# A change to a kernel

A Trainium2 kernel in raw Bass for eight cores. Each change is traced through the code before it is run; then its result is given, and at the end why.

## The inputs

From the reference program:

~~~python
D_MODEL = 2048
BATCH = 8
SEQ = 2048
DEPTH = 1
HEAD_DIM = 64
MIX_WIDTH = D_MODEL
DIFF_WIDTH = MIX_WIDTH // 2
DIFF_HEADS = DIFF_WIDTH // (2 * HEAD_DIM)
SWA_WIDTH = MIX_WIDTH - DIFF_WIDTH
SWA_Q_HEADS = SWA_WIDTH // HEAD_DIM
SWA_KV_HEADS = SWA_Q_HEADS // 4
SWA_GROUP = SWA_Q_HEADS // SWA_KV_HEADS
WINDOW = 128
Q_BLOCK = 128
D_FF = -(-8 * D_MODEL // (3 * 256)) * 256
RMS_EPS = 1e-5
DIFF_Q_COLS = DIFF_HEADS * 2 * HEAD_DIM
DIFF_K_COLS = DIFF_HEADS * 2 * HEAD_DIM
DIFF_V_COLS = DIFF_HEADS * 2 * HEAD_DIM
SWA_Q_COLS = SWA_Q_HEADS * HEAD_DIM
SWA_K_COLS = SWA_KV_HEADS * HEAD_DIM
SWA_V_COLS = SWA_KV_HEADS * HEAD_DIM
IN_COLS = DIFF_Q_COLS + DIFF_K_COLS + DIFF_V_COLS + SWA_Q_COLS + SWA_K_COLS + SWA_V_COLS
def setup_inputs(seed: int = 0) -> dict:
    key = jax.random.key(seed)
    ks = jax.random.split(key, 16)
    f32 = jnp.float32
    nrm = lambda k, shape, s: jax.random.normal(k, shape, f32) * s
    return {
        "x": nrm(ks[0], (BATCH, SEQ, D_MODEL), 1.0),
        "attn_norm_w": 1.0 + nrm(ks[1], (DEPTH, D_MODEL), 0.02),
        "w_in": nrm(ks[2], (DEPTH, D_MODEL, IN_COLS), D_MODEL ** -0.5),
        "lambda_q1": nrm(ks[3], (DEPTH, HEAD_DIM), 0.1),
        "lambda_k1": nrm(ks[4], (DEPTH, HEAD_DIM), 0.1),
        "lambda_q2": nrm(ks[5], (DEPTH, HEAD_DIM), 0.1),
        "lambda_k2": nrm(ks[6], (DEPTH, HEAD_DIM), 0.1),
        "subln_w": 1.0 + nrm(ks[7], (DEPTH, 2 * HEAD_DIM), 0.02),
        "sinks": nrm(ks[8], (DEPTH, SWA_Q_HEADS), 0.5),
        "w_out": nrm(ks[9], (DEPTH, MIX_WIDTH, D_MODEL), MIX_WIDTH ** -0.5),
        "ffn_norm_w": 1.0 + nrm(ks[10], (DEPTH, D_MODEL), 0.02),
        "w_gate": nrm(ks[11], (DEPTH, D_MODEL, D_FF), D_MODEL ** -0.5),
        "w_up": nrm(ks[12], (DEPTH, D_MODEL, D_FF), D_MODEL ** -0.5),
        "w_down": nrm(ks[13], (DEPTH, D_FF, D_MODEL), D_FF ** -0.5),
        "final_norm_w": 1.0 + nrm(ks[14], (D_MODEL,), 0.02),
    }
~~~

## The kernel

This version passes the check below. Parts that the changes do not touch are left out, as marked.

~~~python
import math
from dataclasses import dataclass, field
import numpy as np
import concourse.bass as bass
import concourse.mybir as mybir
from concourse.bass_utils import run_bass_kernel_spmd
F32 = mybir.dt.float32
BF16 = mybir.dt.bfloat16
AF = mybir.ActivationFunctionType
ALU = mybir.AluOpType
AX = mybir.AxisListType
S = 2048
D = 2048
NK = 16
GT = 512
EPS = 1e-5
LAMBDA_INIT = 0.8 - 0.6 * math.exp(-0.3 * 0)
SLOPE_D = [2.0 ** (-8.0 * (h + 1) / 8) for h in range(8)]
SLOPE_S = [2.0 ** (-8.0 * (h + 1) / 16) for h in range(16)]
NSLOT = 5
NOBF = 3
LAG = 2
THIRDS = [(0, 15), (15, 30), (30, 44)]
SPANS = [(t, 0, GT) for _ in range(2) for t in range(4)] + [(0, 0, GT), (1, 0, GT), (2, 0, GT), (3, 0, 256), (3, 256, GT)]
NSPAN = len(SPANS)
UNITS = ([("d", h) for h in range(7, 1, -1)] + [("w", c, i) for c in range(2) for i in range(4)]
         + [("d", 1), ("d", 0)])
KBUF = [0, 1, 0, 1, 0, 1] + [0] * 4 + [1] * 4 + [0, 1]
VBUF = [0, 0, 1, 1, 0, 0] + [1] * 8 + [0, 0]
VSET = {4: 2, 6: 4, 14: 3}
def heads_of(u):
    return [u[1], u[1]] if u[0] == "d" else [8 * u[1] + u[2], 8 * u[1] + 4 + u[2]]
def chunk_of(u):
    return u[1] if u[0] == "d" else 8 + 4 * u[1] + u[2]
def qk_columns():
    cols = [np.arange(128) + h * 128 for h in range(8)]
    cols += [np.arange(128) + 1024 + h * 128 for h in range(8)]
    for c in range(2):
        for i in range(4):
            a, b = 8 * c + i, 8 * c + 4 + i
            cols.append(np.concatenate([np.arange(64) + 3072 + a * 64, np.arange(64) + 3072 + b * 64]))
    cols += [np.arange(128) + 4096 + c * 128 for c in range(2)]
    return cols
def v_columns():
    cols = [np.concatenate([np.arange(128) + 2048 + h * 128 for h in (a, a - 1)]) for a in (7, 5, 3, 1)]
    return cols + [np.arange(256) + 4352]
def out_rows():
    rows = [np.arange(1024)]
    for c in range(2):
        for i in range(4):
            for hd in (8 * c + i, 8 * c + 4 + i):
                rows.append(1024 + hd * 64 + np.arange(64))
    return np.concatenate(rows)
# ... lines 54 to 77 left out
BIAS_G = [(h, dd) for h in range(7, 1, -1) for dd in range(-3, 13)]
BIAS_D = [(0, h, d) for h in (1, 0) for d in range(5)] + [(1, h, d) for h in range(16) for d in range(2)]
BIAS_AT = {("g",) + b: n for n, b in enumerate(BIAS_G)}
BIAS_AT.update({b: len(BIAS_G) + n for n, b in enumerate(BIAS_D)})
NBIAS = len(BIAS_AT)
def far(h, d):
    return d > 0 and SLOPE_D[h] * (128 * (d - 1) + 1) > 124.0
def items_of(u, g, job):
    T0 = 4 * g
    out = []
# ... lines 88 to 118 left out
class Plan:
# ... lines 120 to 123 left out
        self.jobs = []
# ... lines 125 to 135 left out
    def step(self, *s):
        self.steps.append(s)
    def bank(self):
        b = self.banks[self.turn % len(self.banks)]
        self.turn += 1
        return b
    def piece(self, *p):
        self.pieces.append(p)
        self.piece_last.append(-1)
        r = len(self.pieces) - 1
        slot = r if r <= NSLOT else (r - 1) % NSLOT
        self.slot.append(slot)
        self.slot_turn.append(self.slot[:r].count(slot) + 1)
        return r
    def follower(self, r):
        return None if r == NSLOT else r + NSLOT + (1 if r < NSLOT else 0)
    def begin(self, grp):
        n = len(self.groups)
        self.groups.append(grp)
        grp.bank = self.bank()
        grp.first = any(self.piece_last[r] < 0 for r in grp.pieces)
        kind = {"o": "x2", "d": "x2"}.get(grp.kind, grp.kind)
        self.empty[kind] += 1
        grp.seq = self.empty[kind]
        for r in grp.pieces:
            self.piece_last[r] = n
        return n
    def projections(self, units):
# ... lines 164 to 177 left out
        return out
    def whole(self, grp, empty=True):
        n = self.begin(grp)
        self.step("mm", n, 0, grp.count)
        if empty:
            self.step("ev", n)
        self.release(n)
        return n
    def release(self, n):
        for r in self.groups[n].pieces:
            if r in self.final and self.final[r] == id(self.groups[n]):
                if self.follower(r) is not None:
                    self.step("ld", self.follower(r))
    def stretch(self, groups):
        assert not self.rest
        self.rest = groups
        for grp in groups:
            for r in grp.pieces:
                self.final[r] = id(grp)
    def fill(self, cost):
        self.owed += cost
        while self.rest and self.owed >= 0.5:
            grp = self.rest[0]
            if self.done == 0:
                self.current = self.begin(grp)
                self.turned = 0
            k = min(grp.count - self.done, max(1, int(self.owed / grp.cost + 0.5)))
            ripe = [t for t in self.transposes if t[0] > 0]
            if ripe and self.turned < 2:
                at = grp.count * (2 + self.turned) // 4
                if self.done < at:
                    k = min(k, at - self.done)
                else:
                    self.transposes.remove(ripe[0])
                    self.step("tr", ripe[0][1], self.other_bank(grp.bank))
                    self.turned += 1
            self.step("mm", self.current, self.done, self.done + k)
            self.owed -= k * grp.cost
            self.done += k
            if self.done == grp.count:
                self.rest.pop(0)
                self.done = 0
                self.step("ev", self.current)
                self.release(self.current)
                self.after_group()
    def other_bank(self, b):
        return self.bank() if len(self.banks) > 2 else 1 - b
    def all_transposes(self):
        for t in self.transposes:
            self.step("tr", t[1], self.bank())
        self.transposes = []
    def after_group(self):
        for f in self.hooks:
            f()
    def flush(self):
        self.fill(1e6)
        self.owed = 0.0
    def run_jobs(self, jobs, reserve):
        lists = []
        for (n, g) in jobs:
            j = len(self.jobs)
            its = items_of(UNITS[n], g, j)
            first = len(self.items) + sum(len(x) for x in lists)
            lists.append(its)
            self.jobs.append((n, g, first, first + len(its) - 1))
        total = sum(len(x) for x in lists)
        work = sum((grp.count - (self.done if i == 0 else 0)) * grp.cost for i, grp in enumerate(self.rest))
        each = max(0.0, work - reserve * len(jobs)) / total
        boundary = min(reserve, work / len(jobs))
        for its in lists:
            for it in its:
                self.items.append(it)
                i = len(self.items) - 1
                self.step("qk", i)
                if i >= 1 and self.items[i - 1].masks:
                    self.step("mk", i - 1)
                self.fill(each / 2)
# ... lines 255 to 259 left out
    def pv(self, i, boundary):
        if self.items[i].first:
            self.fill(boundary)
        self.step("pv", i)
        if self.items[i].last:
            j = self.items[i].job
            self.step("f1", j)
            self.half_done.append(j)
            self.due.append([1, j])
    def rest_of_output(self):
        while self.half_done:
            self.step("f1b", self.half_done.pop(0))
    def later(self):
        for t in self.transposes:
            t[0] += 1
        for d in list(self.due):
            d[0] -= 1
            if d[0] < 0:
                self.due.remove(d)
                assert len(self.transposes) < NOBF
                self.step("f2", d[1])
                self.transposes.append([0, d[1]])
    def drain(self, last_masks=True):
        n = len(self.items)
        if self.items[n - 1].masks:
            self.step("mk", n - 1)
        for i in range(n - LAG, n):
            self.fill(3)
            self.later()
            self.pv(i, 6)
            self.fill(3)
            self.rest_of_output()
        for _ in range(3):
            self.fill(3)
            self.later()
    def build(self):
# ... lines 296 to 301 left out
        self.banks, self.turn = [0, 1], 0
        nu = len(UNITS)
        for s in range(nu - 2):
            self.stretch(self.projections([s + 1]))
            self.run_jobs([(s, g) for g in range(4)], 12 if UNITS[s][0] == "d" else 6)
            self.flush()
        p = self.projections([nu - 1])
# ... lines 309 to 315 left out
        self.flush()
        self.step("xa")
        self.outproj_a(nu)
        self.outproj_b()
        self.ffn(0)
        self.ffn(1)
    def opening(self):
        q, k = self.piece("wi", UNITS[0][1]), self.piece("wi", 8 + UNITS[0][1])
        v = [[self.piece("wv", a, half) for half in range(2)] for a in range(2)]
        for r in range(NSLOT + 1):
            self.step("ld", r)
        waiting = []
        for tg in range(4):
            gq, gk = Dense("q", UNITS[0][1], tg, [q]), Dense("k", 8 + UNITS[0][1], tg, [k])
            gv = [Dense("v", a, 2 * tg + i, v[a], 2 * a, count=32, cost=0.5) for a in range(2) for i in range(2)]
            if tg == 3:
                for grp in (gq, gk, gv[1], gv[3]):
                    for r in grp.pieces:
                        self.final[r] = id(grp)
            self.step("x", tg, 0)
            for n in waiting[:2]:
                self.step("ev", n)
            self.step("x", tg, 1)
            for n in waiting[2:]:
                self.step("ev", n)
            if tg == 0:
                waiting = [self.begin(gq), self.begin(gk)]
                for i in range(NK):
                    for n in waiting:
                        self.step("mm", n, i, i + 1)
                self.step("S", tg, self.bank())
                waiting.append(self.whole(gv[0], False))
                self.step("B", tg, self.bank())
                waiting += [self.whole(x, False) for x in gv[1:]]
            else:
                self.step("S", tg, self.bank())
                waiting = [self.whole(gq, False)]
                self.step("B", tg, self.bank())
                waiting += [self.whole(x, False) for x in [gk] + gv]
        for n in waiting:
            self.step("ev", n)
    def outproj_a(self, nu):
        while self.due:
            self.later()
        groups = []
        for d in range(NK):
            r = self.piece("wo", d)
            groups += [Dense("o", d, tg, [r], sid=4 + tg) for tg in range(2)]
        for grp in groups:
            for r in grp.pieces:
                self.final[r] = id(grp)
        self.hooks = [self.square_last]
        self.sums = []
        self.rest = groups[:12]
        self.all_transposes()
        self.run_jobs([(nu - 1, 3)], 12)
        self.drain()
        self.flush()
        self.banks = list(range(8))
        self.rest = groups[12:]
        for _ in range(3):
            self.fill(8)
            self.later()
        self.flush()
        self.step("xb")
        self.sums_out()
        self.hooks = []
        assert not self.transposes and not self.due
    def square_last(self):
        grp = self.groups[-1]
        self.step("sq", grp.sid, grp.a)
        self.sums_out()
        if grp.a:
            self.sums.append((grp.sid, grp.a))
    def sums_out(self):
        while self.sums:
            self.step("ac", *self.sums.pop(0))
    def outproj_b(self):
        groups = []
        for d in range(NK):
            r = self.piece("wo", d)
            groups += [Dense("o", d, tg, [r], sid=4 + tg) for tg in (2, 3)]
        self.stretch(groups)
        h2 = [(tg, k) for tg in (0, 1) for k in range(NK)]
        for n in range(32):
            self.fill(16)
            self.square_last()
            if n in (1, 2):
                self.step("S", 4 + n - 1, self.bank())
            if n in (3, 4):
                self.step("B", 4 + n - 3, self.bank())
            for _ in range(2):
                if n >= 4 and h2 and (h2[0][0] == 0 or n >= 5):
                    self.step("h2", *h2.pop(0))
            if n >= 3:
# ... lines 411 to 413 left out
    def ffn(self, half):
        tgs = (2 * half, 2 * half + 1)
        n = 0
        h2 = [(tg, k) for k in range(NK) for tg in (2, 3)] if half == 0 else []
        fo = [(8 + tg, d) for d in range(NK) for tg in (0, 1)] if half == 1 else []
        sid = 6 if half == 0 else 8
        for j in range(3):
# ... lines 421 to 423 left out
        for t, (f0, f1) in enumerate(THIRDS):
            for f in range(f0, f1):
                for kind in ("g", "u"):
# ... lines 427 to 430 left out
                    for grp in pair:
                        self.whole(grp)
                        count += 1
                        if count in (2, 3):
                            self.step("S", sid + count - 2, self.bank())
                        if count in (5, 6):
                            self.step("B", sid + count - 5, self.bank())
                        if count > 6 and h2:
                            self.step("h2", *h2.pop(0))
                            if len(h2) >= 3:
                                self.step("rl", 32 - len(h2) + 2)
                        if count > 6 and fo:
                            self.step("fo", *fo.pop(0))
                            if len(fo) % 2 == 0:
                                self.step("xr", 15 - len(fo) // 2)
                if half == 1 and t == 2 and f % 2:
                    self.step("lw", (f - f0) // 2)
            self.sums = []
            if half == 1 and t == 2:
                self.last_third()
                break
            for d in range(NK):
                r = self.piece("wd", d, t)
                pair = [Dense("d", d, tg, [r], count=f1 - f0, k0=t, sid=8 + tg) for tg in tgs]
                self.final[r] = id(pair[1])
                for grp in pair:
                    self.whole(grp)
                    if t == 2:
                        self.square_last()
            self.sums_out()
    def last_third(self):
        for d in range(7, NK):
            self.step("lw", d)
        fo = []
        for sid in range(10, NSPAN):
            tg, c0, c1 = SPANS[sid]
            for d in range(NK):
                self.whole(Dense("d", d, tg, [], count=14, k0=2, cols=(c0, c1), sid=sid))
                self.square_last()
                if sid > 10 and d == 1:
                    self.step("S", sid - 1, self.bank())
                if sid > 10 and d == 3:
                    self.step("B", sid - 1, self.bank())
                    fo += [(sid - 1, x) for x in range(NK)]
                if fo:
                    self.step("fo", *fo.pop(0))
                if fo and sid == 12:
                    self.step("fo", *fo.pop(0))
            self.sums_out()
        for f in fo:
            self.step("fo", *f)
        self.step("S", NSPAN - 1, self.bank())
        self.step("B", NSPAN - 1, self.bank())
        for d in range(NK):
            self.step("fo", NSPAN - 1, d)
def build_nc():
    nc = bass.Bass("TRN2", target_bir_lowering=False)
    PE, ACT, DVE, POOL, SP = nc.tensor, nc.scalar, nc.vector, nc.gpsimd, nc.sync
    plan = Plan()
    steps, groups, items, jobs, pieces = plan.steps, plan.groups, plan.items, plan.jobs, plan.pieces
    def din(name, shape):
        return nc.dram_tensor(name, shape, F32, kind="ExternalInput").ap()
# ... lines 493 to 500 left out
    out = nc.dram_tensor("out", [D, S], F32, kind="ExternalOutput").ap()
    x2s = nc.dram_tensor("x2s", [32, 128, GT], F32, kind="Internal").ap()
# ... lines 503 to 509 left out
    def at(name, shape, dt, offset):
        return nc.alloc_sbuf_tensor_at(name, shape, dt, offset=offset)
    hT = at("hT", [128, NK, S], BF16, at_a)
    X2 = at("X2", [128, NK, 1024], F32, at_a)
    stage = [at(f"stage{i}", [128, NK, GT], F32, at_b + i * 32768) for i in range(2)]
    OB = at("OB", [128, NK, S], BF16, at_b)
# ... lines 516 to 528 left out
    XS = at("XS", [128, 8, GT], F32, at_c + 16384)
    RS = at("RS", [128, 3, GT], F32, at_c + 39424)
# ... lines 531 to 534 left out
    def const(name, shape, dt):
        n = 2 if dt == BF16 else 4
        for q in shape[1:]:
            n *= q
        t = at(name, shape, dt, place["at"])
        place["at"] += (n + 31) // 32 * 32
        return t
# ... lines 542 to 568 left out
    ps = nc.alloc_psum_tensor("ps", [128, 8, GT], F32)
    def sem(name):
        return nc.alloc_semaphore(name)
    s_set_pool, s_set_dve, s_set_act = sem("s_set_pool"), sem("s_set_dve"), sem("s_set_act")
    s_par = sem("s_par")
    s_x = [[sem(f"s_x{i}{q}") for q in range(4)] for i in range(2)]
    s_w = [sem(f"s_w{i}") for i in range(NSLOT + 1)]
# ... lines 576 to 583 left out
    s_qk = sem("s_qk")
# ... lines 585 to 589 left out
    s_vev = sem("s_vev")
    s_exp = sem("s_exp")
    s_oT = sem("s_oT")
    s_sil = sem("s_sil")
# ... lines 594 to 598 left out
    s_dch = sem("s_dch")
    s_fr = sem("s_fr")
    s_vq = sem("s_vq")
    s_obf = sem("s_obf")
# ... lines 603 to 608 left out
    s_von = sem("s_von")
    exp_end, mk_end, diff_seq = [], [], {}
    ne = nm = 0
    for it in items:
        e = []
        for m in range(2):
            ne += len(it.exps)
            e.append(ne)
        exp_end.append(e)
        nm += 1 if it.masks else 0
        mk_end.append(nm)
    for j, (n, g, a, b) in enumerate(jobs):
        if UNITS[n][0] == "d":
            diff_seq[j] = len(diff_seq) + 1
    ac_done = [15, 30, 45, 60, 90, 90, 120, 120, 150, 150, 165, 180, 195]
    n_sum = {"q": s_qke, "k": s_qke, "v": s_vev, "o": s_x2, "d": s_x2, "g": s_sil, "u": s_glu}
    seq = {"q": 0, "v": 0, "o": 0, "g": 0, "u": 0}
    qk_ready, v_ready, x2_at = {}, {}, {}
    for s in steps:
        if s[0] == "ev":
# ... lines 629 to 632 left out
            if kind == "q":
                qk_ready[grp.kind, grp.a, grp.tg] = grp.seq
            if grp.kind == "o" or grp.kind == "d" and grp.k0 == 2:
                x2_at[grp.sid, grp.a] = grp.seq
            if kind == "v":
                v_ready[grp.a, grp.tg] = grp.seq
    last_of = {}
    for i, it in enumerate(items):
        for (kt, q, col) in it.blocks:
            last_of[it.job, q] = i
    def q_row(u):
        return u[1] if u[0] == "d" else 16 + 4 * u[1] + u[2]
    def k_row(u):
        return 8 + u[1] if u[0] == "d" else 24 + u[1]
    def v_set(u):
        return (7 - u[1]) // 2 if u[0] == "d" else 4
    def v_block(n, kt, m):
        u = UNITS[n]
        if u[0] == "d":
            return Vd[VBUF[n]][:, kt, 1 - u[1] % 2, :]
        return Vs[:, kt, 2 * u[1] + m, :]
    def pv_place(n, m, q):
        if UNITS[n][0] == "w":
            return 5 + m, q * 66
        return (5 + m, q * 130) if q < 3 else (7, m * 130)
    def tile_of(tg, d, c0=0, c1=GT):
        return X2[:, d, tg % 2 * GT + c0:tg % 2 * GT + c1]
    def acc_of(sid):
        tg, c0, c1 = SPANS[sid]
        return acc_in[tg % 2][:] if sid < 4 else rbc[:, 2 + tg % 2, c0:c1]
    def rbc_of(sid):
        tg, c0, c1 = SPANS[sid]
        return rbc[:, tg if sid < 4 else tg % 2, c0:c1]
    def kept(d, f):
        return OB[:, d % 8 * 2 + f // 7, d // 8 * 1024 + f % 7 * 128:d // 8 * 1024 + (f % 7 + 1) * 128]
    def score_bank(i, m):
        return 2 + (2 * i + m) % 3
    def slot(r):
        s = plan.slot[r]
        return wr[:, s, :] if s < NSLOT else wx[:]
    def pe_program():
        freed = [None] * 8
        st = {"tr": 0, "x2": 0, "glu": 0, "third": -1}
        def take(b, sem_, value):
            if freed[b] is not None:
                PE.wait_ge(*freed[b])
            freed[b] = (sem_, value)
        def inputs(n, grp, i):
            if grp.kind == "q" and grp.unit == 0:
                PE.wait_ge(s_hT, grp.tg * 16 + i + 1)
            if grp.kind == "o" and i == 0 and grp.a == 0 and grp.tg % 2 == 0:
                PE.wait_ge(s_oT, st["tr"])
            if grp.kind == "g" and i == 0 and grp.a == 0:
                PE.wait_ge(s_h2, 16 * (grp.tg + 1) if grp.tg < 2 else 64)
            if grp.kind == "d" and i == 0 and st["third"] != (grp.tg // 2, grp.k0):
                PE.wait_ge(s_glu, st["glu"] - 2)
            if grp.kind == "d" and i == grp.count - 1 and st["third"] != (grp.tg // 2, grp.k0):
                PE.wait_ge(s_glu, st["glu"])
                st["third"] = (grp.tg // 2, grp.k0)
        def dense(n, a, b):
            grp = groups[n]
            if a == 0:
                take(grp.bank, n_sum[grp.kind], grp.seq)
                if not grp.pieces and grp.sid == 10:
                    PE.wait_ge(s_wl[grp.a], 32)
                if grp.first:
                    for r in grp.pieces:
                        PE.wait_ge(s_w[plan.slot[r]], 16 * plan.slot_turn[r])
            for i in range(a, b):
                inputs(n, grp, i)
                w = slot(grp.pieces[i // 8 % 2 if grp.kind == "v" else 0]) if grp.pieces else None
                if grp.kind == "v":
                    j, k = i // 16, i % 16
                    t = (2 * grp.tg + j) * 128
                    ins = PE.matmul(out=ps[:, grp.bank, j * 256:(j + 1) * 256], lhsT=hT[:, k, t:t + 128],
                                    rhs=w[:, k % 8 * 256:(k % 8 + 1) * 256], start=(i == 0), stop=(k == 15),
                                    skip_group_check=True)
                else:
                    rhs = {"q": hT, "k": hT, "d": act}.get(grp.kind, OB)
                    c = (grp.tg % 2 if grp.kind == "d" else grp.tg) * GT
                    c0, c1 = grp.cols
                    ins = PE.matmul(out=ps[:, grp.bank, c0:c1],
                                    lhsT=w[:, i * 128:(i + 1) * 128] if grp.pieces else kept(grp.a, i),
                                    rhs=rhs[:, i, c + c0:c + c1], start=(i == 0), stop=(i == grp.count - 1))
                if i == grp.count - 1:
                    ins.then_inc(s_dg, 1)
            if grp.kind == "u" and b == grp.count:
                st["glu"] += 1
        def scores(i):
            it = items[i]
            n, g, first, last = jobs[it.job]
            u = UNITS[n]
            if it.first:
                PE.wait_ge(s_qke, max(qk_ready["q", q_row(u), g], qk_ready["k", k_row(u), g]))
            for m in range(2):
                take(score_bank(i, m), s_exp, exp_end[i][m])
            for x, (kt, q0, nq, col) in enumerate(it.mms):
                for m in range(2):
                    r = slice(m * 64, (m + 1) * 64)
                    c = (4 * g + q0) * 128
                    ins = PE.matmul(out=ps[:, score_bank(i, m), col:col + nq * 128],
                                    lhsT=Kb[KBUF[n]][r, kt * 128:(kt + 1) * 128],
                                    rhs=Qb[n % 2][r, c:c + nq * 128], start=True, stop=True)
                    if x == len(it.mms) - 1:
                        ins.then_inc(s_qk, 1)
        def values(i):
            it = items[i]
            n, g, first, last = jobs[it.job]
            u = UNITS[n]
            if it.first:
                for b in ((5, 6, 7) if u[0] == "d" else (5, 6)):
                    take(b, s_fr, it.job + 1)
                PE.wait_ge(s_vev, v_ready[v_set(u), 2 * g + 1])
                st["opened"] = set()
                if u[0] == "w":
                    PE.wait_ge(s_von, 3)
            if it.masks:
                PE.wait_ge(s_msk, mk_end[i])
            else:
                PE.wait_ge(s_exp, exp_end[i][1])
            for x, (kt, q, col) in enumerate(it.blocks):
                for m in range(2):
                    b, c = pv_place(n, m, q)
                    v = v_block(n, kt, m)
                    w = 130 if u[0] == "d" else 66
                    ins = PE.matmul(out=ps[:, b, c:c + w], lhsT=pT[:, i % 3, m, col:col + 128], rhs=v,
                                    start=b not in st["opened"], stop=last_of[it.job, q] == i, skip_group_check=True)
                    st["opened"].add(b)
            ins.then_inc(s_pv, 1)
        def transposes(j, b):
            n = jobs[j][0]
            st["tr"] += 1
            take(b, s_oT, st["tr"])
            if UNITS[n][0] == "d":
                PE.wait_ge(s_obf, diff_seq[j])
            else:
                PE.wait_ge(s_fr, j + 1)
            tp = ps[:, b, 0:256].bitcast(BF16)
            for q in range(4):
                ins = PE.transpose(out=tp[:, q * 128:(q + 1) * 128], in_=obf[:, j % NOBF, q, :], identity=ident[:])
            ins.then_inc(s_tr, 1)
        def sums(sid, b):
            acc = acc_of(sid)
            n = (SPANS[sid][2] - SPANS[sid][1]) // 128
            take(b, s_v, sid + 1)
            PE.wait_ge(s_ac, ac_done[sid])
            for j in range(n):
                ins = PE.matmul(out=ps[:, b, j:j + 1], lhsT=acc[:, j * 128:(j + 1) * 128], rhs=ones[:, 0:1],
                                start=(j == 0), stop=True, skip_group_check=True)
            ins.then_inc(s_S, 1)
        def spread(sid, b):
            take(b, s_rb, sid + 1)
            PE.wait_ge(s_rs, sid + 1)
            for j in range((SPANS[sid][2] - SPANS[sid][1]) // 128):
                ins = PE.matmul(out=ps[:, b, j * 128:(j + 1) * 128],
                                lhsT=rst[:, sid, j:j + 1].broadcast_to([128, 128]), rhs=identf[:],
                                start=(j == 0), stop=True, skip_group_check=True)
            ins.then_inc(s_B, 1)
        PE.wait_ge(s_set_pool, 12)
        PE.wait_ge(s_von, 2)
        for s in steps:
            if s[0] == "mm":
                dense(*s[1:])
            elif s[0] == "qk":
                scores(s[1])
            elif s[0] == "pv":
                values(s[1])
            elif s[0] == "tr":
                transposes(*s[1:])
            elif s[0] == "S":
                sums(*s[1:])
            elif s[0] == "B":
                spread(*s[1:])
    def act_program():
        st = {"e": 0, "ring": 0, "tr": 0}
        def exps(i):
            it = items[i]
            if i == 0:
                ACT.wait_ge(s_ac, 60)
            if i >= 3:
                ACT.wait_ge(s_pv, i - 2)
            for m in range(2):
                ACT.wait_ge(s_qk, 2 * i + m + 1)
                for (col, nc_, b) in it.exps:
                    ACT.activation(out=pT[:, i % 3, m, col:col + nc_], in_=ps[:, score_bank(i, m), col:col + nc_],
                                   func=AF.Exp, scale=0.125, bias=bias[:, b[m]:b[m] + 1]).then_inc(s_exp, 1)
        def square(sid, k, src):
            if k == 0:
                if sid >= 2:
                    ACT.wait_ge(s_S, min(sid - 1, 10))
                dst = acc_of(sid)
            else:
# ... lines 825 to 831 left out
        def empty(n):
            grp = groups[n]
            if grp.kind == "v":
                ACT.wait_ge(s_dg, n + 1)
                if grp.a < 2:
                    ACT.wait_ge(s_rs, grp.tg // 2 + 1)
                for j in range(2):
                    t = 2 * grp.tg + j
                    src = ps[:, grp.bank, j * 256:(j + 1) * 256]
                    if grp.a < 4:
                        dst, src = Vd[VBUF[grp.unit]][:, t, :, 0:128], src.rearrange("p (h e) -> p h e", h=2)
                    else:
                        dst, src = Vs[:, t, :, 0:64], src.rearrange("p (h e) -> p h e", h=4)
                    ins = ACT.activation(out=dst, in_=src, func=AF.Copy, scale=rst[:, t // 4, t % 4:t % 4 + 1])
                ins.then_inc(s_vev, 1)
            elif grp.kind == "g":
                ACT.wait_ge(s_dg, n + 1)
                if grp.seq > 2:
                    ACT.wait_ge(s_glu, grp.seq - 2)
                ACT.activation(out=sg[:, (grp.seq - 1) % 2, :], in_=ps[:, grp.bank, :],
                               func=AF.Silu).then_inc(s_sil, 1)
        def output(j, b):
            n, g, first, last = jobs[j]
            st["tr"] += 1
            ACT.wait_ge(s_tr, st["tr"])
            ACT.activation(out=OB[:, chunk_of(UNITS[n]), g * GT:(g + 1) * GT], in_=ps[:, b, 0:256].bitcast(BF16),
                           func=AF.Copy).then_inc(s_oT, 1)
        def constants():
            ACT.wait_ge(s_set_dve, 4)
            ACT.activation(out=lsm[:, 2:4], in_=lsm[:, 0:2], func=AF.Exp).then_inc(s_set_act, 1)
            ACT.wait_ge(s_set_pool, 12)
            for h in range(16):
                ACT.activation(out=sinkp[:, h:h + 1], in_=Td[:, 0:1], func=AF.Exp, scale=SLOPE_S[h],
                               bias=sinkbc[:, h:h + 1]).then_inc(s_set_act, 1)
        for s in steps:
            if s[0] == "x":
                for k in range(8 * s[2], 8 * s[2] + 8):
                    if k % 4 == 0:
                        ACT.wait_ge(s_x[s[1] % 2][k // 4], 16 * (s[1] // 2 + 1))
                    square(s[1], k, stage[s[1] % 2][:, k, :])
                if s[1:] == (0, 1):
# ... lines 873 to 890 left out
                    ACT.wait_ge(s_h2, 32)
                elif sid in (8, 9):
                    ACT.wait_ge(s_h2, 64)
                elif sid >= 10:
                    ACT.wait_ge(s_fo, 32)
                ACT.activation(out=rbc_of(sid), in_=ps[:, b, 0:SPANS[sid][2] - SPANS[sid][1]],
                               func=AF.Copy).then_inc(s_rb, 1)
    def dve_program():
        st = {"sq": 0, "ac": 0, "dch": 0, "h2": 0, "x2": {}}
        sq_at = {}
        def chained(ins):
            ins.then_inc(s_dch, 1)
            st["dch"] += 1
        def add_square(sid, k):
            DVE.wait_ge(s_sq, sq_at[sid, k])
            if st["ac"]:
                DVE.wait_ge(s_ac, st["ac"])
            r = st["ac"]
            acc = acc_of(sid)
            src = sq_in[:, r % 3, :] if sid < 4 else sqr[:, r % 2, SPANS[sid][1]:SPANS[sid][2]]
            st["ac"] += 1
            DVE.tensor_tensor(out=acc, in0=acc, in1=src, op=ALU.add).then_inc(s_ac, 1)
        def prepare(tg, half):
            for k in range(8 * half, 8 * half + 8):
                if k % 4 == 0:
                    DVE.wait_ge(s_x[tg % 2][k // 4], 16 * (tg // 2 + 1))
                DVE.tensor_scalar(out=hT[:, k, tg * GT:(tg + 1) * GT], in0=stage[tg % 2][:, k, :],
                                  scalar1=nw[:, 0, k:k + 1], scalar2=None, op0=ALU.mult).then_inc(s_hT, 1)
                st["sq"] += 1
                sq_at[tg, k] = st["sq"]
                if k >= 2:
                    add_square(tg, k - 1)
            if half:
                add_square(tg, NK - 1)
        def empty(n):
            grp = groups[n]
            if grp.kind in ("v", "g"):
                return
            src = ps[:, grp.bank, grp.cols[0]:grp.cols[1]]
            if grp.kind in ("q", "k"):
                if grp.unit == 0:
                    DVE.wait_ge(s_rb, grp.tg + 1)
                DVE.wait_ge(s_dg, n + 1)
                dst = Qb[grp.unit % 2] if grp.kind == "q" else Kb[KBUF[grp.unit]]
                DVE.tensor_tensor(out=dst[:, grp.tg * GT:(grp.tg + 1) * GT], in0=src, in1=rbc[:, grp.tg, :],
                                  op=ALU.mult).then_inc(s_qke, 1)
            elif grp.kind == "u":
                if grp.seq == 1:
                    for i in range(8):
                        DVE.wait_ge(s_xt[i], 64)
                DVE.wait_ge(s_sil, grp.seq)
                DVE.wait_ge(s_dg, n + 1)
                f = grp.a - THIRDS[grp.a // 15][0]
                DVE.tensor_tensor(out=act[:, f, grp.tg % 2 * GT:(grp.tg % 2 + 1) * GT],
                                  in0=sg[:, (grp.seq - 1) % 2, :], in1=src, op=ALU.mult).then_inc(s_glu, 1)
            else:
                if grp.kind == "o" and grp.tg >= 2:
                    j = 2 * grp.a + grp.tg - 2
                    DVE.wait_ge(s_xl[j % 8], 16 * (j // 8 + 1))
                    dst = XS[:, j % 8, :]
                else:
                    dst = tile_of(grp.tg, grp.a, *grp.cols)
                    before = st["x2"].get((grp.tg, grp.a))
                    if before:
                        DVE.wait_ge(s_x2, before)
                    else:
                        DVE.wait_ge(s_xa[grp.a], 16 if grp.tg < 2 else 32)
                    st["x2"][grp.tg, grp.a] = grp.seq
                DVE.wait_ge(s_dg, n + 1)
                DVE.tensor_tensor(out=dst, in0=src, in1=dst, op=ALU.add).then_inc(s_x2, 1)
        def mask(i):
            it = items[i]
            DVE.wait_ge(s_exp, exp_end[i][1])
            for x, (col, nb, which) in enumerate(it.masks):
                tile = (maskC if which == "C" else maskP)[:]
                for m in range(2 if nb > 1 else 1):
# ... lines 967 to 975 left out
        def diff_output(j, last):
# ... lines 977 to 990 left out
            for q in range(4):
                src = o6[:, q, 0:128] if q < 3 else o7[:, 1, 0:128]
                ins = DVE.scalar_tensor_tensor(out=ost[:, q, :], in0=src, scalar=rn[:, q:q + 1], in1=ost[:, q, :],
                                               op0=ALU.mult, op1=ALU.add)
            ins.then_inc(s_fr, 1)
        def head_squares(j):
            DVE.wait_ge(s_fr, j + 1)
            chained(DVE.tensor_tensor(out=sqo[:], in0=ost[:], in1=ost[:], op=ALU.mult))
            DVE.wait_ge(s_dch, st["dch"])
            chained(DVE.tensor_reduce(out=ssq[:], in_=sqo[:], axis=AX.X, op=ALU.add))
            DVE.wait_ge(s_dch, st["dch"])
            DVE.tensor_scalar(out=vq[:], in0=ssq[:], scalar1=1.0 / 128, scalar2=EPS, op0=ALU.mult,
                              op1=ALU.add).then_inc(s_vq, 1)
        def window_output(j, u, last):
# ... lines 1005 to 1014 left out
            for m in range(2):
                ins = DVE.tensor_tensor(out=obf[:, j % NOBF, :, m * 64:(m + 1) * 64], in0=o[m][:, :, 0:64],
                                        in1=rden[:, m, :].unsqueeze(2).broadcast_to([128, 4, 64]), op=ALU.mult)
            ins.then_inc(s_fr, 1)
        def normalised(j):
            DVE.wait_ge(s_rq, diff_seq[j])
            if j >= NOBF:
                DVE.wait_ge(s_tr, j - 2)
            for q in range(4):
                ins = DVE.scalar_tensor_tensor(out=obf[:, j % NOBF, q, :], in0=ost[:, q, :], scalar=rq[:, q:q + 1],
                                               in1=sublnbc, op0=ALU.mult, op1=ALU.mult)
            ins.then_inc(s_obf, 1)
# ... lines 1027 to 1040 left out
        def final(sid, d):
            tg, c0, c1 = SPANS[sid]
            if d == 0:
                DVE.wait_ge(s_rb, sid + 1)
            DVE.wait_ge(s_x2, x2_at[sid, d])
            dst = tile_of(tg, d, c0, c1)
            DVE.scalar_tensor_tensor(out=dst, in0=dst, scalar=nw[:, 2, d:d + 1], in1=rbc_of(sid),
                                     op0=ALU.mult, op1=ALU.mult).then_inc(s_fo, 1)
# ... lines 1049 to 1078 left out
        for s in steps:
# ... lines 1080 to 1093 left out
            elif s[0] == "f1":
                n, g, first, last = jobs[s[1]]
                if UNITS[n][0] == "d":
                    diff_output(s[1], last)
                else:
                    window_output(s[1], UNITS[n], last)
            elif s[0] == "f1b":
                if s[1] in diff_seq:
# ... lines 1102 to 1108 left out
            elif s[0] == "ac":
                add_square(*s[1:])
            elif s[0] == "h2":
                ffn_input(*s[1:])
            elif s[0] == "fo":
                final(*s[1:])
    def pool_program():
        st = {"set": 0}
        def made(ins):
            ins.then_inc(s_set_pool, 1)
            st["set"] += 1
        def selected(tile, op, fill, base_, pattern, cm):
            POOL.wait_ge(s_set_pool, st["set"])
            made(POOL.affine_select(out=tile[:], in_=tile[:], compare_op=op, fill=fill, base=base_, pattern=pattern,
                                    channel_multiplier=cm))
        def source(name, a, *more):
            if name == "wi":
                return wi[a], 2048
            if name == "wv":
                return wv[a, more[0]], 2048
            if name == "wd":
                f0, f1 = THIRDS[more[0]]
                return wd[a][:, f0 * 128:f1 * 128], (f1 - f0) * 128
            return {"wo": wo, "wg": wg, "wu": wu}[name][a], 2048
        def load(r):
            if r >= len(pieces):
                return
            if r > NSLOT:
                POOL.wait_ge(s_dg, plan.piece_last[before[r]] + 1)
            src, n = source(*pieces[r])
            POOL.dma_start(out=slot(r)[:, 0:n], in_=src).then_inc(s_w[plan.slot[r]], 16)
        def load_kept(d):
            if d == 0:
                POOL.wait_ge(s_dg, last_in[0] + 1)
            if d == 8:
                POOL.wait_ge(s_dg, last_in[1] + 1)
            for h in range(2):
                f0 = (THIRDS[2][0] + 7 * h) * 128
                c = d // 8 * 1024
                POOL.dma_start(out=OB[:, d % 8 * 2 + h, c:c + 896], in_=wd[d][:, f0:f0 + 896]).then_inc(s_wl[d], 16)
        before = {plan.follower(r): r for r in range(len(pieces))}
        last_in = [max(n for n, grp in enumerate(groups) if grp.kind == "u" and grp.tg // 2 == h) for h in range(2)]
        load(0)
        load(1)
        made(POOL.memset(ident[:], 0.0))
        selected(ident, ALU.not_equal, 1.0, 0, [[-1, 128]], 1)
        made(POOL.memset(identf[:], 0.0))
        selected(identf, ALU.not_equal, 1.0, 0, [[-1, 128]], 1)
        made(POOL.memset(ones[:], 1.0))
        made(POOL.memset(nh[:], -0.5))
        made(POOL.memset(maskC[:], 1.0))
        selected(maskC, ALU.is_ge, 0.0, 0, [[1, 128]], -1)
        made(POOL.memset(maskP[:], 1.0))
        selected(maskP, ALU.is_ge, 0.0, -1, [[-1, 128]], 1)
        made(POOL.iota(Tg[:], pattern=[[-128, 16]], base=128, channel_multiplier=1,
                       allow_small_or_imprecise_dtypes=True))
        made(POOL.iota(Td[:], pattern=[[-128, 5]], base=-64, channel_multiplier=1,
                       allow_small_or_imprecise_dtypes=True))
        for i in range(2):
            POOL.memset(Vd[i][:, :, :, 128:130], 1.0).then_inc(s_von, 1)
        POOL.wait_ge(s_x[0][3], 16)
        for r in range(2, NSLOT + 1):
            load(r)
        last3 = max(b for (n, g, a, b) in jobs if n == 3)
        first4 = min(j for j, (n, g, a, b) in enumerate(jobs) if n == 4)
        for s in steps:
            if s[0] == "ld" and s[1] > NSLOT:
                load(s[1])
            elif s[0] == "S":
                POOL.wait_ge(s_v, s[1] + 1)
                n = (SPANS[s[1]][2] - SPANS[s[1]][1]) // 128
                POOL.tensor_tensor(out=rst[:, s[1], 0:n], in0=vv[:, s[1], 0:n], in1=nh[:, 0:n],
                                   op=ALU.pow).then_inc(s_rs, 1)
            elif s[0] == "lw":
                load_kept(s[1])
            elif s[0] == "f1b":
                j = s[1]
                if j in diff_seq:
                    POOL.wait_ge(s_vq, diff_seq[j])
                    POOL.tensor_tensor(out=rq[:], in0=vq[:], in1=nh[:], op=ALU.pow).then_inc(s_rq, 1)
                if j == first4:
                    POOL.wait_ge(s_pv, last3 + 1)
                    POOL.memset(Vs[:, :, :, 64:66], 1.0).then_inc(s_von, 1)
    def sp_program():
        st = {"fo": 0, "sq": 64}
        sq_at = {}
        def x_load(tg):
            if tg == 1:
                SP.wait_ge(s_x[0][3], 16)
            if tg >= 2:
                SP.wait_ge(s_hT, 16 * (tg - 1))
                SP.wait_ge(s_sq, 16 * (tg - 1))
            for q in range(4):
                SP.dma_start(out=stage[tg % 2][:, 4 * q:4 * q + 4, :],
                             in_=xT_k[:, 4 * q:4 * q + 4, tg * GT:(tg + 1) * GT]).then_inc(s_x[tg % 2][q], 16)
        def second_half_x(j):
            d, tg = j // 2, 2 + j % 2
            if j >= 8:
                SP.wait_ge(s_xt[j % 8], 16 * (j // 8))
                SP.wait_ge(s_sq, sq_at[(j - 8) // 2, 2 + j % 2])
            SP.dma_start(out=XS[:, j % 8, :],
                         in_=xT[d * 128:(d + 1) * 128, tg * GT:(tg + 1) * GT]).then_inc(s_xl[j % 8], 16)
        SP.dma_start(out=par[:], in_=params).then_inc(s_par, 16)
        x_load(0)
        for tg in range(1, 4):
            x_load(tg)
        for s in steps:
            if s[0] == "xa":
                SP.wait_ge(s_dg, 144)
                for d in range(NK):
                    SP.dma_start(out=X2[:, d, :], in_=xT[d * 128:(d + 1) * 128, 0:1024]).then_inc(s_xa[d], 16)
            elif s[0] == "xb":
                SP.wait_ge(s_pv, len(items))
                for j in range(8):
                    second_half_x(j)
            elif s[0] == "xl":
                if s[1] < 32:
                    second_half_x(s[1])
            elif s[0] == "sq":
                sid, d = s[1:]
                st["sq"] += 1
                if sid in (6, 7):
                    j = 2 * d + sid - 6
                    sq_at[d, sid - 4] = st["sq"]
                    SP.wait_ge(s_x2, x2_at[sid, d])
                    SP.dma_start(out=x2s[j], in_=XS[:, j % 8, :]).then_inc(s_xt[j % 8], 16)
            elif s[0] == "rl":
                j = s[1]
                SP.wait_ge(s_xt[j % 8], 16 * (j // 8 + 1))
                if j < 3:
                    SP.wait_ge(s_tr, 64)
                else:
                    SP.wait_ge(s_h2, 32 + j - 2)
                SP.dma_start(out=RS[:, j % 3, :], in_=x2s[j]).then_inc(s_rl[j % 3], 16)
            elif s[0] == "fo":
                sid, d = s[1:]
                tg, c0, c1 = SPANS[sid]
                st["fo"] += 1
                SP.wait_ge(s_fo, st["fo"])
                SP.dma_start(out=out[d * 128:(d + 1) * 128, tg * GT + c0:tg * GT + c1],
                             in_=tile_of(tg, d, c0, c1)).then_inc(s_st[d] if sid < 10 else s_sl, 16)
            elif s[0] == "xr":
                d = s[1]
                SP.wait_ge(s_st[d], 32)
                SP.dma_start(out=X2[:, d, :].rearrange("p (t n) -> p t n", t=2),
                             in_=x2s[2 * d:2 * d + 2].rearrange("j p n -> p j n")).then_inc(s_xa[d], 16)
        for d in range(NK):
            SP.wait_ge(s_st[d], 32)
        SP.wait_ge(s_sl, 16 * 16 * (NSPAN - 10))
    pe_program()
    act_program()
# ... lines 1260 to 1263 left out
_NC_CACHE = {}
def kernel(x, attn_norm_w, w_in, lambda_q1, lambda_k1, lambda_q2, lambda_k2, subln_w, sinks, w_out,
# ... lines 1266 to 1269 left out
    def by_column(w, cols):
        return w[:, cols].reshape(-1, 128, len(cols)).transpose(1, 0, 2).reshape(128, -1)
    vset = [by_column(w_in, c) for c in v_columns()]
    norms = [f(attn_norm_w)[0], f(ffn_norm_w)[0], f(final_norm_w)]
    small = [f(a)[0] for a in (sinks, subln_w, lambda_q1, lambda_k1, lambda_q2, lambda_k2)]
    shared = {
# ... lines 1276 to 1281 left out
        "params": f(np.concatenate([w.reshape(16, 128).T for w in norms] + [np.tile(v, (128, 1)) for v in small], axis=1)),
# ... lines 1283 to 1290 left out
~~~

## The check

Each version is built for the chip and then run in the instruction-level simulator with its race detector on. The run must end, and the outputs must be finite and agree with the reference within bounds. A version can fail by a data race, a semaphore race, a deadlock, NaN or inf, wrong values, a read of memory that it has not written, or a refusal by the build. The simulator fills memory that was never written with NaN and refuses most reads of bytes that still belong to an earlier tile.

## Change 1, to the kernel above

~~~diff
--- before.py
+++ after.py
@@ -343,10 +343,17 @@
                 for i in range(NK):
                     for n in waiting:
                         self.step("mm", n, i, i + 1)
+                waiting.append(self.whole(gv[0], False))
                 self.step("S", tg, self.bank())
-                waiting.append(self.whole(gv[0], False))
+                waiting.append(self.whole(gv[1], False))
                 self.step("B", tg, self.bank())
-                waiting += [self.whole(x, False) for x in gv[1:]]
+                waiting += [self.whole(x, False) for x in gv[2:]]
+            elif tg == 1:
+                waiting = [self.whole(gq, False)]
+                self.step("S", tg, self.bank())
+                waiting.append(self.whole(gk, False))
+                self.step("B", tg, self.bank())
+                waiting += [self.whole(x, False) for x in gv]
             else:
                 self.step("S", tg, self.bank())
                 waiting = [self.whole(gq, False)]
@@ -372,6 +379,7 @@
         self.drain()
         self.flush()
         self.banks = list(range(8))
+        self.step("wide")
         self.rest = groups[12:]
         for _ in range(3):
             self.fill(8)
@@ -724,8 +732,11 @@
             u = UNITS[n]
             if it.first:
                 PE.wait_ge(s_qke, max(qk_ready["q", q_row(u), g], qk_ready["k", k_row(u), g]))
-            for m in range(2):
-                take(score_bank(i, m), s_exp, exp_end[i][m])
+            if i >= 1:
+                PE.wait_ge(s_exp, exp_end[i - 1][0])
+            else:
+                for m in range(3):
+                    take(2 + m, s_exp, 1)
             for x, (kt, q0, nq, col) in enumerate(it.mms):
                 for m in range(2):
                     r = slice(m * 64, (m + 1) * 64)
@@ -740,11 +751,14 @@
             n, g, first, last = jobs[it.job]
             u = UNITS[n]
             if it.first:
-                for b in ((5, 6, 7) if u[0] == "d" else (5, 6)):
-                    take(b, s_fr, it.job + 1)
+                if it.job:
+                    PE.wait_ge(s_fr, it.job)
+                else:
+                    for b in (5, 6, 7):
+                        take(b, s_fr, 1)
                 PE.wait_ge(s_vev, v_ready[v_set(u), 2 * g + 1])
                 st["opened"] = set()
-                if u[0] == "w":
+                if u[0] == "w" and jobs[it.job - 1][0] != n and UNITS[n - 1][0] == "d":
                     PE.wait_ge(s_von, 3)
             if it.masks:
                 PE.wait_ge(s_msk, mk_end[i])
@@ -791,6 +805,11 @@
         PE.wait_ge(s_set_pool, 12)
         PE.wait_ge(s_von, 2)
         for s in steps:
+            if s[0] == "wide":
+                for b in (2, 3, 4):
+                    freed[b] = (s_exp, exp_end[-1][1])
+                for b in (5, 6, 7):
+                    freed[b] = (s_fr, len(jobs))
             if s[0] == "mm":
                 dense(*s[1:])
             elif s[0] == "qk":
@@ -918,10 +937,11 @@
                                   scalar1=nw[:, 0, k:k + 1], scalar2=None, op0=ALU.mult).then_inc(s_hT, 1)
                 st["sq"] += 1
                 sq_at[tg, k] = st["sq"]
-                if k >= 2:
+                if k >= 2 and (tg or k < 8):
                     add_square(tg, k - 1)
             if half:
-                add_square(tg, NK - 1)
+                for k in range(NK - 1 if tg else 7, NK):
+                    add_square(tg, k)
         def empty(n):
             grp = groups[n]
             if grp.kind in ("v", "g"):
@@ -1166,8 +1186,9 @@
                        allow_small_or_imprecise_dtypes=True))
         for i in range(2):
             POOL.memset(Vd[i][:, :, :, 128:130], 1.0).then_inc(s_von, 1)
-        POOL.wait_ge(s_x[0][3], 16)
         for r in range(2, NSLOT + 1):
+            if r % 2 == 0:
+                POOL.wait_ge(s_x[0][1 + r // 2], 16)
             load(r)
         last3 = max(b for (n, g, a, b) in jobs if n == 3)
         first4 = min(j for j, (n, g, a, b) in enumerate(jobs) if n == 4)
@@ -1194,7 +1215,7 @@
         sq_at = {}
         def x_load(tg):
             if tg == 1:
-                SP.wait_ge(s_x[0][3], 16)
+                SP.wait_ge(s_w[3], 16)
             if tg >= 2:
                 SP.wait_ge(s_hT, 16 * (tg - 1))
                 SP.wait_ge(s_sq, 16 * (tg - 1))
~~~

### Trace

1. The hunks in order.
 - `opening`, tg 0: order of v groups against the S and B steps; for tg 1 a `q` group before S and `gk` before B. Touches PSUM banks by rotation, `waiting`, group numbers, s_dg counts.
 - `outproj_a`: a step "wide" after banks become 0..7.
 - `scores`: `take(score_bank)` replaced by a wait on `exp_end[i - 1][0]`; first item takes banks 2, 3, 4.
 - `values`: takes of 5, 6, 7 replaced by `s_fr >= it.job`; the `s_von >= 3` wait narrowed.
 - PE loop: "wide" sets `freed` for banks 2..7.
 - `prepare`: for tg 0 the adds of squares 7..14 move to the second half's end.
 - POOL: loads 2..5 wait on quarters of x instead of the last one.
 - SP: x_load(1) waits on `s_w[3]` instead of `s_x[0][3]`.

2. Scores: is bank reuse covered? Banks are `2 + (2*i + m) % 3`. Item 0 uses 2, 3; item 1 uses 4, 2; item 2 uses 3, 4; item 3 uses 2, 3. The use before item i, m=0 is flat index 2i-3, that is item i-2, m=1. The use before item i, m=1 is 2i-2, item i-1, m=0. Required: `exp_end[i-2][1]` and `exp_end[i-1][0]`. ACT emits exps m=0 then m=1 per item in order, all incrementing s_exp, so `exp_end[i-1][0]` exceeds `exp_end[i-2][1]`. ScalarE is strict FIFO and the increments ride on the activations, so the count implies the earlier ones. One wait covers both banks.

3. Item 0: `for m in range(3): take(2 + m, s_exp, 1)` waits on the earlier owners of banks 2, 3, 4 (from the opening) and records (s_exp, 1). Item 1 uses bank 4 first time; its owner was waited for at item 0. Does any step take banks 2..4 between item 0 and "wide"? `self.banks, self.turn = [0, 1], 0` is set in `build` before the stretches, so dense, transposes and S/B use banks 0 and 1. Opening's last evs precede item 0 in the steps, so there is no circular wait. Any deadlock from item 1 waiting on `exp_end[0][0]` before its matmuls? Item 0's scores are already issued and ACT needs s_qk 1. ACT i=0 waits `s_ac >= 60`, from opening. This closes.

4. Stale freed entries: after item 0 the values for 2..4 are (s_exp, 1), replaced at "wide" by `exp_end[-1][1]`. "wide" comes after `drain` and `flush`, when every item has been issued, so `exp_end[-1][1]` is the final count. Correct, and reachable, since every pv has been issued. Are banks 2..7 taken between? `all_transposes` and `run_jobs` in outproj_a precede `self.banks = list(range(8))`, so banks 0, 1. A transposes step inside `fill` uses `other_bank`, with two banks `1 - b`. No use escapes.

5. Values: old wait at job j's first item was the last value recorded for banks 5, 6, 7. For j≥1 the previous job's output is `s_fr` j. Job j-1's take recorded `it.job + 1`, that is j, for 5, 6. Bank 7 is used only by "d" jobs; it recorded the last d job, at most j. `s_fr >= it.job` with s_fr incremented once per job by `diff_output` or `window_output` (`ins.then_inc(s_fr, 1)`). Part of both is left out, but the increments are on the last instruction. Same-engine order on VectorE is FIFO, so a higher count covers earlier reads in banks 5..7 to the extent the old wait did. Is f1 of job j-1 before pv of job j's first item? `pv` emits "f1" directly at the last item. Fine.

6. Window banks: w jobs write banks 5 and 6; the first d job after w writes 7, whose reader was d job's f1, finished with smaller s_fr. Job 0 takes 5, 6, 7: owners are opening groups. After "wide", banks 5..7 carry (s_fr, len(jobs)); the last job's f1 is in `drain`'s pv, before "wide". The final count equals len(jobs) provided each job increments once, consistent with old `it.job + 1`. For "f1" of the last job the DVE's progress depends on earlier steps only. Closed.

7. `s_von >= 3`: condition `jobs[it.job - 1][0] != n and UNITS[n - 1][0] == "d"`. UNITS 0..5 are d 7..2, then n=6 first w. At the first w job, job 24 (4 per unit), jobs[23][0] = 5, UNITS[5] is "d": waits. Later w jobs come later in PE order; the count 3 stays met. PE is in order at the queue, and a wait earlier in PE's stream holds all later ones. Closed. The memset at `first4` is unchanged.

8. The race detector's view: wait transitivity. The old wait on s_exp for the score bank gave PE knowledge of ACT progress. A wait `>=` on an in-order single-engine semaphore gives at least the same. s_fr from DVE likewise. Values read pT after `s_exp exp_end[i][1]` or s_msk, unchanged. Qb/Kb overwrites by DVE rest on s_dg from PE: unchanged.

9. Opening tg 0: `waiting` = [q, k, gv0, gv1, gv2, gv3] as before; the order is unchanged, only S and B positions shift. Two groups q and k, then gv0, S, gv1, B, gv2, gv3. The bank count is not printed for the opening (`build` left out), but `items` begin at 2..7 after takes, so `list(range(8))` is likely. Eight takes: q0 k1 v2 S3 v4 B5 v6 v7. Evs of tg 0 come after "x",1,0 (first two) and after "x",1,1 (the rest). tg 1: q takes bank 0, whose release is DVE's ev q (s_qke 1). Does DVE's ev q need B? `s_rb >= 1`: B of tg 0 was issued in PE before. Good.

10. tg 1 order: q(0) S(1) k(2) B(3) v(4..7). S takes bank 1: owner k of tg 0, s_qke 2, from the ev step in waiting[:2], between x(1,0) and x(1,1). k takes bank 2: owner gv0, s_vev 1, ACT ev after x(1,1). B takes bank 3: owner S0, `s_v` 1. v takes 4: gv1. Bank 5: B0, s_rb 1. Banks 6, 7: gv2, gv3.
 Does any circularity arise? ACT's ev of v at tg 0 needs s_rs 1, POOL after s_v 1 by DVE after S. S0 needs `ac_done[0]` = 15. ACT x(1,*) squares need s_x quarters for tg 1; loading them depends on SP's `s_w[3]`. DVE's prepare(1) precedes ev for gv, and needs only x and squares. Under the old order S1 came before q. In tg 1 q needs s_hT 17..32, from DVE prepare(1, ·), with ev q, k of tg 0 between the halves. Those need s_dg of q and k (issued at the start) and s_rb from ACT at step B. Where ACT handles "B" is in step order: B0 precedes "x",1,0. B0 on PE now follows gv1, all of whose inputs are ready. No cycle.

11. Group numbering: `dense` increments s_dg in PE completion order, and n follows `begin` order. For tg 0, begin order is q, k, gv0, gv1, gv2, gv3, same as issue. tg 1: q, k, v. `s_dg >= n + 1`: q's last matmul then k's, in order. SP `s_dg >= 144` is unchanged as group counts do not change. Seq numbers are per kind in begin order, and evs follow that order.

12. gq/gv pieces: `grp.first` is by piece_last; gv0 waits s_w of pieces v[0] (2, 3), gv1 in list order: `for a in range(2) for i in range(2)` gives gv[0] and gv[1] on a=0, gv[2], gv[3] on a=1. So S0 now follows gv0, requiring pieces 2 and 3, and B0 follows gv1, same pieces. Pieces 2, 3 load on POOL after s_x[0][2]; pieces 4, 5 after s_x[0][3] (1 + 4//2 = 3). r=2: index 2. Range is 4 quarters, fine. POOL reaches rst only after those loads: S0's `pow` comes after. No cycle: s_x[0] comes from SP, unconditioned.

13. SP: x_load(1) waits `s_w[3] >= 16`. s_w has NSLOT+1 = 6 entries. Piece 3 is slot 3 (`r if r <= NSLOT`). Could a later load of slot 3 increment it beyond 16 before SP waits? The follower of piece 3 is r=9, waiting on s_dg for the last user of piece 3 in tg 3, which needs x of tg 3, hence SP past this wait. So the increment set is exact: no semaphore race. Cycle: piece 3 load needs s_x[0][2], from x_load(0), already issued. Fine.
 What ordering did the removed `s_x[0][3]` wait give? x_load(1) writes stage[1], at at_b + 32768; OB overlays it much later. Did anything earlier live there? Nothing printed. tg 2 waits s_hT and s_sq and is unaffected.

14. Does s_sq >= 16 guarantee stage[0] read by ACT? Unchanged. s_hT increments unchanged.

15. `prepare` tg 0: half 0, k=2..7 adds squares 1..6. Half 1: `tg or k < 8` is false for tg 0, so no adds in the loop; then k = 7..15 adds. Total 6 + 9 = 15, `ac_done[0]` = 15. tg≥1: k≥2 adds, final 15: the same 15. The order of adds 1..15 is preserved so `src` index r % 3 matches square order (ACT's `square` partly left out).

16. Deadlock question: ACT writes sq_in in a 3-slot ring, so square 7, 8, 9 and later wait for s_ac of earlier adds. DVE adds now come after all hT of half 1; these wait only on s_x[0][2], s_x[0][3], no ACT. So ACT stalls but DVE proceeds, then adds with `s_sq >= sq_at[0, k]`. sq_at for all k is set in the loop before use (st["sq"] = k+1). Ring: the add of 7 needs square 7; ACT has it once add 4 is done. No cycle.

17. Does the ring count st["sq"] on DVE match s_sq? It increments per k, as before. SP `st = {"sq": 64}` unaffected. add_square waits `s_ac >= st["ac"]`, its own previous add, now not separated by a tensor_scalar; the wait holds.

18. S0's PE wait `s_ac >= 15`: does DVE progress to 15 depend on PE? tg 0 has no ev before. PE q/k mms need s_hT 1..16, then gv0, S0. Closed. ACT order: x(0,1) then constants (partly left out), whose waits `s_set_pool >= 12` and `s_set_dve >= 4`. POOL reaches 12 before its x waits. Where the DVE emits constants for s_set_dve is left out and unchanged in the step tuple.

19. Does any code match steps by the kind "wide"? ACT, DVE, POOL, SP chains use elif names; an unknown step falls through on the printed branches. The DVE chain has left-out lines, but all are `s[0] ==` tests. `n_steps` indices are not used.

20. tg 1 with "S" in other engines: DVE's S step (s_v) waits s_S; its position relative to ev steps is unchanged, since mm steps do nothing there. ACT likewise. For engines other than PE only S/B/ev/x order matters, and that is identical to before. PE alone moved. PE's S1 waits `s_ac >= 30`, B1 waits `s_rs >= 2`. k of tg 1 between them waits s_vev 1: ACT ev gv0 comes before ACT's S1/B1, no dependence on S1. `ACT.wait_ge(s_rs, grp.tg // 2 + 1)` for gv tg 0, 1 (block pairs) is 1: satisfied by S0. Good.

21. v groups at tg 1 banks 4..7: gv1's ev on ACT before ACT's B1; bank 5 s_rb 1. B1 takes bank 3 with s_v 1. tg 2: S takes bank 0 (q1, s_qke 3), whose ev comes after x(2,0) and needs s_rb 2. B1 precedes. Closed; if the opening pool were smaller than 8 the old code with two extra groups in flight would have the same total of eight takes per tg.

22. Weighing: all counts agree. The riskiest new access is the scores matmul into a bank with only one wait, closed by ACT's ordered s_exp increments and `exp_end[i - 1][0]`; second is x_load(1)'s wait on `s_w[3]`, closed by the follower's dependence. The forecast is a pass, with residual doubt on unseen lines of `square` and `build`.

Verdict before the run: it passes the check (chance of passing: 87 in 100).

### Result

The version passed the check. It also gave the right result on a Trainium2 chip.

## Why change 1 passed

A near version failed with a data race:

~~~text
PsumBankConflict: PSUM bank conflict (core 0): PE WRITE(ps) and the earlier PE WRITE(ps) both use PSUM bank 2, partitions 0-31, and nothing orders them: the earlier instruction is PE instruction #673 and engine PE is only synchronized with PE instructions through #576. PSUM collision: two Tensor Engine matmuls from different row tiles (stationary operands at SBUF partitions 0 and 64, tiling mode 64x128) write the same PSUM bank quadrant (partitions 0-127 and 0-127) without ordering. The PE array runs different row tiles of one tiling mode concurrently; on trn2 this is NRT error 1004 (PSUM_COLLISION) at 4 or more fp32 columns per matmul and silently wrong sums at 1-2 columns.
[cut]
~~~

From that version to this one:

~~~diff
--- before.py
+++ after.py
@@ -733,7 +733,7 @@
             if it.first:
                 PE.wait_ge(s_qke, max(qk_ready["q", q_row(u), g], qk_ready["k", k_row(u), g]))
-            if i >= 2:
+            if i >= 1:
                 PE.wait_ge(s_exp, exp_end[i - 1][0])
-            elif i == 0:
+            else:
                 for m in range(3):
                     take(2 + m, s_exp, 1)
~~~

The change could most easily have broken at the score banks. With `2 + (2 * i + m) % 3`, item 1's m=1 writes bank 2, which item 0's m=0 filled. It now relies on a single line: `if i >= 1: PE.wait_ge(s_exp, exp_end[i - 1][0])`. That count comes after ACT has read item 0's bank 2, so item 0's matmuls there are complete. For every later i, the previous users of the two banks are item i-2, m=1 and item i-1, m=0. Both come at or before that count, because ACT issues the exps in that order.

The near version had `if i >= 2` and `elif i == 0`, so item 1 had no wait for its score banks. The message fits: bank 2, stationary operands at partitions 0 and 64, which are the slices `m * 64` for m=0 and m=1. The message names no items, but only item 1's wait differs between the two versions and item 1 writes bank 2 only with m=1, so the pair is item 0's m=0 and item 1's m=1. The deciding rule, stated by the Trainium skill's page on PSUM and by the message, is that different row tiles of one tiling mode must not write one bank quadrant unordered; PE program order does not supply that order. Without the wait, ACT's read of item 0's scores could also be overwritten (not run).

The trace in hindsight. Step 2 decided it: it derived both earlier users of each score bank and matched them to `exp_end[i - 1][0]`; step 3 covered item 0 and bank 4. Step 2 treated the hazard as bank reuse after ACT's read and did not name the row tiles at partitions 0 and 64, but the same wait closes both. Step 9 guessed `list(range(8))` for the opening, and steps 10 and 21 lean on it. Steps 10 and 11 rest on the left-out lines that number `grp.seq` for s_qke, since `begin` counts q and k separately. Steps 5, 16, 18 and 19 touch partly left-out code. The result settles these for the simulator run, and the right result was also obtained on the chip.

To carry over. When per-bank PSUM waits are replaced by one shared wait, find the earlier writer of each bank for the first few items too, and require a wait or an explicit drain between matmuls from different row tiles of one tiling mode that write the same bank quadrant.
